# A change to a kernel

A Trainium2 kernel in raw Bass. Each change is traced through the code before it is run; then its result is given, and at the end why.

## The inputs

From the reference program:

~~~python
D_MODEL = 1024
BATCH = 1
SEQ = 512
DEPTH = 1
DEC_BATCH = 8
DEC_SEQ = 16
PAST_LEN = 512
CHUNK = 64
Q_BLOCK = 128
H_ATT = 8
HEAD_DIM = 64
D_ATT = H_ATT * HEAD_DIM
H_SSD = 8
SSD_HEAD_DIM = 64
D_SSD = H_SSD * SSD_HEAD_DIM
SSD_GROUPS = 2
HEADS_PER_GROUP = H_SSD // SSD_GROUPS
SSD_STATE = 64
CONV_W = 4
CONV_DIM = D_SSD + 2 * SSD_GROUPS * SSD_STATE
D_IN = 3 * D_ATT + D_SSD + CONV_DIM + H_SSD
N_KEYS = 128
N_EXPERTS = N_KEYS * N_KEYS
PEER_HEADS = 8
PEER_TOPK = 16
PEER_QDIM = 128
PEER_HALF = PEER_QDIM // 2
PEER_BLOCK = 256
EPS = 1e-6
kernel_name = "hybrid_stickbreak_ssd_peer_stream_step"
_drawn_inputs = setup_inputs
def setup_inputs(seed: int = 0) -> dict:
    key = jax.random.key(seed)
    ks = jax.random.split(key, 32)
    f32 = jnp.float32
    def nrm(k, shape, scale):
        return jax.random.normal(k, shape, f32) * scale
    L = DEPTH
    dt0 = jnp.exp(jax.random.uniform(ks[20], (L, H_SSD), f32, np.log(1e-3), np.log(1e-1)))
    return {
        "x_prompt": nrm(ks[0], (BATCH, SEQ, D_MODEL), 1.0),
        "x_sample": nrm(ks[1], (DEC_BATCH, DEC_SEQ, D_MODEL), 1.0),
        "c_prompt": nrm(ks[2], (BATCH, D_MODEL), 1.0),
        "c_sample": nrm(ks[3], (DEC_BATCH, D_MODEL), 1.0),
        "cache_k": nrm(ks[4], (L, DEC_BATCH, PAST_LEN, H_ATT, HEAD_DIM), 1.0),
        "cache_v": nrm(ks[5], (L, DEC_BATCH, PAST_LEN, H_ATT, HEAD_DIM), 1.0),
        "state_ssm": nrm(ks[6], (L, DEC_BATCH, H_SSD, SSD_HEAD_DIM, SSD_STATE), 0.5),
        "state_conv": nrm(ks[7], (L, DEC_BATCH, CONV_W - 1, CONV_DIM), 1.0),
        "w_ada": nrm(ks[8], (L, D_MODEL, 6 * D_MODEL), 0.5 * D_MODEL ** -0.5),
        "b_ada": nrm(ks[9], (L, 6 * D_MODEL), 0.01),
        "g_pre_mix": 1.0 + nrm(ks[10], (L, D_MODEL), 0.05),
        "g_post_mix": 1.0 + nrm(ks[11], (L, D_MODEL), 0.05),
        "g_pre_ffn": 1.0 + nrm(ks[12], (L, D_MODEL), 0.05),
        "g_post_ffn": 1.0 + nrm(ks[13], (L, D_MODEL), 0.05),
        "w_in": nrm(ks[14], (L, D_MODEL, D_IN), D_MODEL ** -0.5),
        "conv_w": nrm(ks[15], (L, CONV_W, 1, CONV_DIM), CONV_W ** -0.5),
        "conv_b": nrm(ks[16], (L, CONV_DIM), 0.01),
        "dt_bias": dt0 + jnp.log(-jnp.expm1(-dt0)),
        "a_log": jnp.log(jax.random.uniform(ks[17], (L, H_SSD), f32, 1.0, 16.0)),
        "d_skip": 1.0 + nrm(ks[18], (L, H_SSD), 0.05),
        "g_attn_norm": 1.0 + nrm(ks[19], (L, D_ATT), 0.05),
        "g_ssd_norm": 1.0 + nrm(ks[21], (L, D_SSD), 0.05),
        "w_out": nrm(ks[22], (L, D_ATT + D_SSD, D_MODEL), (D_ATT + D_SSD) ** -0.5),
        "w_pq": nrm(ks[23], (L, D_MODEL, PEER_HEADS * PEER_QDIM), D_MODEL ** -0.5),
        "sub_keys": nrm(ks[24], (L, 2, N_KEYS, PEER_HALF), PEER_HALF ** -0.5),
        "u_tab": nrm(ks[25], (L, N_EXPERTS, D_MODEL), D_MODEL ** -0.5),
        "v_tab": nrm(ks[26], (L, N_EXPERTS, D_MODEL), D_MODEL ** -0.5),
    }
def setup_inputs(seed=0):
    import zlib
    import numpy as np
    out = dict(_drawn_inputs(seed))
    spreads = {}
    factors = {'g_post_ffn': 3.926, 'conv_b': 3.235}
    for name, (base, spread) in spreads.items():
        noise = np.random.default_rng([zlib.crc32(name.encode()), seed]).standard_normal(out[name].shape)
        drawn = base * np.exp(spread * noise) if base else spread * noise
        out[name] = __import__('jax').numpy.asarray(drawn.astype(out[name].dtype))
    for name, factor in factors.items():
        out[name] = (out[name] * factor).astype(out[name].dtype)
    return out
~~~

## The kernel

This version passes the check below. Parts that the changes do not touch are left out, as marked.

~~~python
from contextlib import ExitStack, contextmanager
import numpy as np
import concourse.bass as bass
from concourse import mybir
F32 = mybir.dt.float32
F32R = mybir.dt.float32r
BF16 = mybir.dt.bfloat16
U32 = mybir.dt.uint32
ALU = mybir.AluOpType
ACT = mybir.ActivationFunctionType
AX = mybir.AxisListType.X
ds = bass.ds
P = 128
D = 1024
KD = D // P
SEQ = 512
NSEQ, LSEQ = 8, 16
NT = 5
TOK = NT * P
HALF = TOK // 2
PAST = 512
H, HD = 8, 64
NCOND = 1 + NSEQ
ADA = 6 * D
CW = 4
SEGP = CW - 1 + SEQ
SEGS = CW - 1 + LSEQ
CONVW = SEGP + NSEQ * SEGS
CONVO = CONVW - (CW - 1)
# ... lines 30 to 35 left out
def next_at(nc):
    return -(-nc.sbuf_base // 32) * 32
# ... lines 38 to 43 left out
ATT_W, ATT_S = 2560, 4 * (PAST + LSEQ)
class Constants:
# ... lines 46 to 53 left out
    def fill(self, pool):
# ... lines 55 to 70 left out
        for v in blocks:
            keep(v, ALU.is_ge, 0, [[-LSEQ, NSEQ], [0, LSEQ]], 1)
        pool.wait_ge(built, self.n_built)
        for v in blocks:
            keep(v, ALU.is_ge, LSEQ - 1, [[LSEQ, NSEQ], [0, LSEQ]], -1)
# ... lines 76 to 84 left out
def condition_chunk(pe, m, out, w):
    for k in range(KD):
        j = k % NQ
        mm = pe.matmul(out[CPAD * j:CPAD * (j + 1), :], m.silu_c[:, k, :], w[:, k, :], start=(k < NQ), stop=(k >= KD - NQ))
    return mm
def condition_columns(pe, m, colp, row, half):
    for j in range(2):
        for k in range(4 * half, 4 * half + 4):
            at = (j * KD + k) * NCOND
            mm = pe.matmul(colp[:, at:at + NCOND], row[:, 2 * j + half, (k % 4) * P:(k % 4 + 1) * P], m.sel[:, 0:NCOND],
                           start=True, stop=True)
    return mm
def take_columns(dve, m, colp, bcol, gcol, which, half, scaled):
    ks = slice(4 * half, 4 * half + 4)
# ... lines 99 to 105 left out
def ada_chunk(T, n):
    return T["w_ada"][n] if isinstance(n, int) else T["w_ada"][ds(n, 1)].rearrange("a p k n -> (a p) k n")
class SplitRing:
    def __init__(self, sem, name, blocks, sb=None, memory=None):
# ... lines 110 to 117 left out
    def load(self, eng, n, s, first=False):
        if not first:
            eng.wait_ge(self.high_done, n - 1)
            eng.wait_ge(self.low_done, n - 1)
        src = self.blocks[n] if isinstance(n, int) else self.blocks[ds(n, 1)].rearrange("a p k c -> (a p) k c")
        eng.dma_start(self.raw[:, s, :, :], src).then_inc(self.came[s], 16)
# ... lines 124 to 127 left out
def column_products(nc, sem, ps, name, ring, n_blocks, src, high, low, sink, ahead=None):
    acc = ps(name + "_acc", [P, 2, 2, 512])
    made, taken = sem(name + "_made"), sem(name + "_taken")
    src_high, src_low = sem(name + "_src_high"), sem(name + "_src_low")
    with nc.Block() as block:
        @block.sync
        def _(sp):
            if ahead is not None:
                ahead(sp)
            with sp.Fori(1, n_blocks // 2) as i:
                for s in range(2):
                    ring.load(sp, i * 2 + s, s)
        @block.vector
        def _(dve):
            def split(n, s, first=False):
                dve.wait_ge(ring.came[s], 16 if first else n * 8 + (16 - 8 * s))
                if not first:
                    dve.wait_ge(made, n - 1)
# ... lines 146 to 148 left out
            for k in range(KD if src is not None else 0):
                dve.tensor_copy(high[:, k, :], src[:, k, :]).then_inc(src_high, 1)
                dve.wait_ge(src_high, k + 1)
                dve.tensor_tensor(low[:, k, :], src[:, k, :], high[:, k, :].bitcast(F32), ALU.subtract
# ... lines 153 to 158 left out
        def _(pe):
            def blk(n, s, first=False):
# ... lines 161 to 163 left out
                for k in range(KD):
                    if first and s == 0 and src is not None:
# ... lines 166 to 171 left out
                mm.then_inc(made, 1)
# ... lines 173 to 178 left out
        def _(act):
            sink(act, acc, made, taken)
class Front:
    def __init__(self, nc, m, sem, sb, ps):
# ... lines 183 to 189 stand in the diff
        room_at = next_at(nc)
        sb("front_room", [P, 2 * KD * 512])
        self.junk = at("junk1", low_at, [P, 2, D])
        self.wa = [at("wa0", m.oN_at, [P, KD, 512]), at("wa1", m.vz_at, [P, KD, 512]),
                   at("wa2_", room_at, [P, KD, 512]), at("wa3_", room_at + 4 * KD * 512, [P, KD, 512])]
        raw_at = [m.oN_at, m.oN_at + 4 * VZ_AT[1], room_at + 4 * KD * 512, room_at + 4 * KD * (512 + 256)]
        self.raw = [at(f"w_vz{c}", raw_at[c], [P, KD, VZ[c]]) for c in range(4)]
        self.raw_low = [at(f"w_vz_low{c}", raw_at[c], [P, KD, VZ[c]], F32R) for c in range(4)]
        self.raw_high = [at(f"w_vz_high{c}", self.hT_at + (c % 2) * 4 * KD * VZ[0], [P, KD, VZ[c]], F32R) for c in range(4)]
        self.xpad = at("xpad", room_at, [P, 6, CONVW])
        self.acc = ps("proj_acc", [P, 2, 2, 512])
def front(nc, m, T, sem, sb, ps, x, constants):
    NCH, NB = 2 * D // 512, 14
    ORDER = (0, 2, 1, 3)
    f = Front(nc, m, sem, sb, ps)
    ring, high, low, dst, xpad, acc, wa = f.ring, f.high, f.low, f.hT, f.xpad, f.acc, f.wa
    ring.blocks = T["w_cols"]
# ... lines 207 to 213 stand in the diff
    colp, cacc = ps("mod_col_ps", [P, 512]), ps("mod_ps", [P, 2, 512])
    small_in, wa_in = sem("mod_small_in"), [sem(f"wa_in{s}") for s in range(NCH)]
    x_in = [sem(f"x_in{t}") for t in range(NT)]
    rows_in, pads_in = [sem(f"w_vz_in{c}") for c in range(4)], sem("pads_in")
    padded, sel_done, silu_done = sem("mod_padded"), sem("mod_sel"), sem("mod_silu")
    chunk_done, row_done, col_done, scaled = sem("mod_chunk"), sem("mod_row"), sem("mod_cols"), sem("mod_scaled")
# ... lines 220 to 222 left out
    made, taken = sem("proj_made"), sem("proj_taken")
    w_high, w_low = sem("w_vz_high_done"), sem("w_vz_low_done")
    vz_made, vz_taken = sem("vz_made"), sem("vz_taken")
    zeroed, conv, conv_silu = sem("pad_zero"), sem("conv_step"), sem("conv_silu")
# ... lines 227 to 232 stand in the diff
        @block.sync
        def _(eng):
            def rows(c):
# ... lines 236 to 239 left out
            for i, n in enumerate(ORDER):
                eng.dma_start(wa[i][:, :, :], T["w_ada"][n]).then_inc(wa_in[i], 16)
            for n in range(2):
                ring.load(eng, n, n, True)
            eng.wait_ge(chunk_done, NCH)
            for c in range(4):
                rows(c)
            for j in range(6):
                eng.dma_start(by_seq(xpad[:, j, SEGP:])[:, :, 0:CW - 1], T["state_conv"][:, j]).then_inc(pads_in, 16)
# ... lines 249 to 252 left out
            for g in range(2):
                eng.dma_start(m.d_col[64 * g:64 * g + 64, :], T["d_skip"][g].partition_broadcast(64)).then_inc(pads_in, 16)
            with eng.Fori(1, NB // 2) as i:
                for s in range(2):
# ... lines 257 to 262 stand in the diff
                eng.dma_start(T["conv_out"][:, j, 0, :], xpad[:, j, SEGP - (CW - 1):SEGP]).then_inc(conv_out, 16)
                eng.dma_start(T["conv_out"][:, j, 1:NCOND, :], by_seq(xpad[:, j, SEGP:])[:, :, SEGS - (CW - 1):]
                              ).then_inc(conv_out, 16)
            for t in range(NT):
# ... lines 267 to 270 left out
        def _(pool):
            pool.memset(m.silu_c[:, :, :], 0.0).then_inc(padded, 1)
            pool.memset(m.sel[:, :], 0.0).then_inc(padded, 1)
            constants.fill(pool)
            pool.wait_ge(mean, 1)
            pool.tensor_tensor(m.rstd[:, :], m.stat[:, :], m.mhalf[:, 0:NT], ALU.pow).then_inc(rstd, 1)
            for n in range(2):
# ... lines 278 to 283 stand in the diff
            act.dma_start(bcol[:, :, :], T["b_cols"][:, 0:2, :]).then_inc(small_in, 16)
            act.dma_start(gcol[:, :], T["g_pre_mix"]).then_inc(small_in, 16)
            act.wait_ge(small_in, 48)
            act.wait_ge(padded, 1)
# ... lines 288 to 293 left out
            for k in range(KD):
                act.wait_ge(turned, k + 1)
                act.copy(dst[:, k, 0:SEQ], pr[:, k % 2, :])
                act.copy(dst[:, k, SEQ:], sa[:, k % 2, 0:P]).then_inc(shifted, 1)
# ... lines 298 to 300 left out
            for q in range(2):
                act.wait_ge(applied, 6 * q + 6)
                for k in range(4 * q, 4 * q + 4):
                    act.copy(high[:, k, :], dst[:, k, :]).then_inc(src_high, 1)
            with act.Fori(0, 4) as i:
                for s in range(2):
                    act.wait_ge(made, i * 2 + (s + 1))
                    act.copy(m.qkT[:, ds(i * 2 + s, 1), :].rearrange("p a (h n) -> p (a h) n", h=2),
                             acc[:, s, :, 0:HALF]).then_inc(taken, 1)
            for n in range(8, NB):
                s, j = n % 2, n - 8
                act.wait_ge(made, n + 1)
                act.copy(xpad[:, j, CW - 1:CW - 1 + HALF], acc[:, s, 0, 0:HALF])
                act.copy(xpad[:, j, CW - 1 + HALF:SEGP], acc[:, s, 1, 0:SEQ - HALF])
                act.copy(by_seq(xpad[:, j, SEGP:])[:, :, CW - 1:], by_seq(acc[:, s, 1, SEQ - HALF:HALF])).then_inc(taken, 1)
            def take(c, t):
                i = c * NT + t
                out, half = (m.vN, c) if c < 2 else (m.zN, c - 2)
                act.wait_ge(vz_made, i + 1)
# ... lines 320 to 332 left out
            for j in range(6):
                act.wait_ge(conv, 18 + j + 1)
                act.activation(m.xc[:, j, 0:CONVO], m.xc[:, j, 0:CONVO], ACT.Silu).then_inc(conv_silu, 1)
# ... lines 336 to 339 left out
        def _(pe):
            def chunk(i):
                pe.wait_ge(wa_in[i], 16)
                if i >= 2:
                    pe.wait_ge(row_done, i - 1)
                condition_chunk(pe, m, cacc[:, i % 2, :], wa[i][:, :, :]).then_inc(chunk_done, 1)
# ... lines 346 to 367 left out
            for i in range(1, NCH):
                chunk(i)
                if i % 2:
                    pe.wait_ge(row_done, i + 1)
                    condition_columns(pe, m, colp, row, i // 2).then_inc(col_done, 1)
            pe.wait_ge(shifted, KD)
            for half in range(2):
                for s in range(2):
# ... lines 376 to 378 left out
                    if half:
                        mm.then_inc(made, 1)
            with pe.Fori(1, NB // 2) as i:
                for s in range(2):
                    pe.wait_ge(ring.low_done, i * 2 + (s + 1))
                    pe.wait_ge(taken, i * 2 + (s - 1))
                    products(s, range(KD)).then_inc(made, 1)
            pe.wait_ge(taken, NB)
            for c in range(4):
                pe.wait_ge(w_low, c + 1)
                for t in range(NT):
# ... lines 390 to 397 left out
                    mm.then_inc(vz_made, 1)
        @block.vector
        def _(dve):
# ... lines 401 to 404 left out
            def take_row(i):
                dve.wait_ge(chunk_done, i + 1)
                dve.tensor_copy(row[:, ORDER[i], :], cacc[:, i % 2, :]).then_inc(row_done, 1)
            def modulate(q):
# ... lines 409 to 412 left out
                for k in range(4 * q, 4 * q + 4):
                    dve.tensor_scalar(dst[:, k, 0:SEQ], dst[:, k, 0:SEQ], m.scale[:, 0, k, 0:1], m.shift[:, 0, k, 0:1],
                                      ALU.mult, ALU.add).then_inc(applied, 1)
                for step, v, op in ((0, m.scale, ALU.mult), (1, m.shift, ALU.add)):
                    if step:
                        dve.wait_ge(applied, 6 * q + 5)
                    sample = dst[:, 4 * q:4 * q + 4, SEQ:].rearrange("p k (b i) -> p k b i", b=NSEQ)
                    dve.tensor_tensor(sample, sample, spread(v[:, 0, 4 * q:4 * q + 4, 1:NCOND], 3, LSEQ), op
                                      ).then_inc(applied, 1)
            def lows(q):
                for k in range(4 * q, 4 * q + 4):
                    dve.wait_ge(src_high, k + 1)
                    dve.tensor_tensor(low[:, k, :], dst[:, k, :], high[:, k, :].bitcast(F32), ALU.subtract
                                      ).then_inc(src_low, 1)
            def split_rows(c):
                dve.wait_ge(rows_in[c], 16)
                if c >= 2:
                    dve.wait_ge(vz_made, NT * (c - 1))
# ... lines 431 to 441 left out
            dve.wait_ge(small_in, 48)
# ... lines 443 to 451 left out
            with dve.Fori(1, NB // 2) as i:
                for s in range(2):
                    n = i * 2 + s
                    dve.wait_ge(ring.came[s], n * 8 + (16 - 8 * s))
                    dve.wait_ge(made, n - 1)
# ... lines 457 to 460 left out
            dve.wait_ge(zeroed, 1)
            dve.wait_ge(pads_in, 16 * 12)
            dve.wait_ge(taken, NB)
            for w in range(CW):
                for j in range(6):
                    src = xpad[:, j, w:w + CONVO]
                    if w:
                        dve.wait_ge(conv, (w - 1) * 6 + j + 1)
                        dve.scalar_tensor_tensor(m.xc[:, j, 0:CONVO], src, conv_w[:, j, w:w + 1], m.xc[:, j, 0:CONVO],
                                                 ALU.mult, ALU.add).then_inc(conv, 1)
                    else:
                        dve.tensor_scalar(m.xc[:, j, 0:CONVO], src, conv_w[:, j, 0:1], conv_b[:, j:j + 1],
# ... lines 473 to 483 left out
            dve.scalar_tensor_tensor(m.dtA[:, :, :], m.dt[:, :, :], -1.0, spread(a8[:, :], 1, NT), ALU.mult, ALU.mult
                                     ).then_inc(dt_step, 1)
def scan(nc, m, T, sem, sb, ps):
# ... lines 487 to 501 stand in the diff
    W = sb("W", [P, 2, H, P])
# ... lines 503 to 511 stand in the diff
    rows = ps("scan_rows", [P, H, P])
    xsP, yd, yo, S = (ps(n, [P, 512]) for n in ("scan_xs", "scan_yd", "scan_yo", "scan_S"))
# ... lines 514 to 520 stand in the diff
    state_step, y_step = sem("state_step"), sem("y_step")
    st_in, st_out, masked = sem("ssm_in"), sem("ssm_out_sem"), sem("scan_masked")
# ... lines 523 to 529 stand in the diff
        return v[64 * g:64 * g + 64, :, g * 256:(g + 1) * 256]
    with nc.Block() as block:
        @block.sync
        def _(eng):
            def load(n):
# ... lines 535 to 545 stand in the diff
            for j, at in enumerate(GATE_AT):
                eng.dma_start(ba[CPAD * j:CPAD * j + NCOND, :], T["b_ada"][at:at + 512].partition_broadcast(NCOND)
                              ).then_inc(small_in, 16)
            for n in range(2, NCH):
                load(n)
# ... lines 551 to 553 left out
            eng.wait_ge(state_step, 1 + 4 * NP)
            for g in range(2):
                r = slice(64 * g, 64 * g + 64)
                eng.dma_start(T["ssm_out"][r, 0, :], state[r, g * 256:(g + 1) * 256]).then_inc(st_out, 16)
            eng.wait_ge(gates_added, 1)
            for j in range(NQ):
                eng.dma_start(T["gates"][j // 2, :, j % 2 * 512:(j % 2 + 1) * 512], gate_rows[CPAD * j:CPAD * j + NCOND, :]
                              ).then_inc(gates_out, 16)
            eng.wait_ge(gates_out, 16 * NQ)
            eng.wait_ge(st_out, 64)
# ... lines 564 to 588 stand in the diff
            pool.memset(m.att_keep_s[:, :], 1.0).then_inc(hide_made, 1)
            pool.tensor_scalar(m.att_corner[:, :], m.later[:, 0, :], -1.0, -FAR, ALU.add, ALU.mult).then_inc(hide_made, 1)
            pool.wait_ge(hide_made, 4)
            for g, t in ATT_AT:
# ... lines 593 to 595 left out
            pool.memset(m.att_keep_s[:, PAST + LSEQ - 1:ATT_S:PAST + LSEQ], 0.0).then_inc(hide_made, 1)
        @block.tensor
        def _(pe):
            def chunk(n):
                pe.wait_ge(wa_in[n % 2], n // 2 * 16 + 16)
                if n:
                    pe.wait_ge(row_done, n)
                condition_chunk(pe, m, ada[:, :], wa[:, n % 2, :, :]).then_inc(chunk_done, 1)
            def decays(p):
                w, t = (1 if sampled(p) else 0), ORDER[p]
                if p:
                    pe.wait_ge(x_ready, 3 * p)
                    pe.wait_ge(w_ready, p)
                pe.matmul(cs[:, 0:H], m.upto[:, w, :], dtA[:, t, :], start=True, stop=True)
                pe.matmul(cs[:, H:], m.later[:, w, :], dtA[:, t, :], start=True, stop=True).then_inc(cum_made, 1)
# ... lines 611 to 617 left out
                                       start=False, stop=(h == hs + 3))
                if sampled(p):
                    for h in range(H):
# ... lines 621 to 627 stand in the diff
                for j in range(4):
                    pe.transpose(xsP[:, j * P:(j + 1) * P], column(p, j), m.ident[:, :])
                pe.transpose(bP, column(p, 4), m.ident[:, :]).then_inc(cb_made, 1)
            def outputs(p):
# ... lines 632 to 634 left out
                pe.wait_ge(skip_ready, 4)
# ... lines 636 to 639 left out
                for j in range(4):
                    pe.matmul(yd[:, j * P:(j + 1) * P], column(p, j), skip[:, j, :], start=(j == 0), stop=False)
                    for h in (2 * j, 2 * j + 1):
                        pe.matmul(yd[:, h * HD:(h + 1) * HD], W[:, s, h, :], xdt[:, s, h, :], start=False, stop=(h == H - 1))
                if sampled(p):
                    pe.wait_ge(masked, 3)
                    pe.wait_ge(st_in, 32)
                    for b in range(NSEQ):
                        mm = pe.matmul(yo[:, :], CTm[:, b * P:(b + 1) * P], sst[:, b, :], start=(b == 0), stop=(b == NSEQ - 1))
                    mm.then_inc(y_made, 1)
                else:
                    pe.wait_ge(state_step, 1 + 4 * prompts(p))
                    if p > ORDER.index(NP):
                        pe.wait_ge(s_taken, 2 * NSEQ)
                    pe.matmul(yo[:, :], column(p, 5), state[:, :], start=True, stop=True)
                    pe.matmul(S[:, :], Bn[:, s, :], xdte[:, s, :, :].rearrange("p h d -> p (h d)"),
                              start=True, stop=True).then_inc(y_made, 1)
            def sample_states(p):
                pe.wait_ge(bm_ready, 1)
                pe.wait_ge(x_ready, 3 * p + 3)
                pe.wait_ge(state_step, 1 + 4 * prompts(p))
# ... lines 661 to 684 left out
            pe.wait_ge(row_done, NCH)
            condition_columns(pe, m, ada, row[:, 2:6, :], 0)
            condition_columns(pe, m, ada, row[:, 2:6, :], 1).then_inc(col_done, 1)
            outputs(4)
            pe.wait_ge(scaled, 6)
            for j, n in enumerate((0, 1, 6, 7)):
                mm = pe.matmul(ada[CPAD * j:CPAD * (j + 1), :], m.sel[:, :], row[:, n, :], start=True, stop=True)
            mm.then_inc(gates_made, 1)
        @block.scalar
        def _(act):
            act.preload_act_table_set("natural_log_exp_and_others")
            for p in range(NT):
# ... lines 697 to 706 left out
                if p >= 2 and sampled(p - 2):
                    act.wait_ge(aged, 2)
                elif p >= 2:
                    act.wait_ge(state_step, 1 + 4 * prompts(p - 2) + 2)
                last = ends if sampled(p) else rows[:, :, P - 1:P]
# ... lines 712 to 719 left out
        def _(dve):
            for j in range(4):
                dve.tensor_scalar(skip[:, j, :], m.ident[:, :], m.d_col[:, j:j + 1], None, ALU.mult).then_inc(skip_ready, 1)
            def take_row(n):
                dve.wait_ge(chunk_done, n + 1)
                dve.tensor_copy(row[:, n, :], ada[:, :]).then_inc(row_done, 1)
            def decays(p):
# ... lines 727 to 731 left out
                dve.tensor_tensor(xdt[:, s, :, :], xs, spread(m.dt[:, ORDER[p], :], 2, HD), ALU.mult).then_inc(x_ready, 1)
# ... lines 733 to 738 left out
                for g in range(2):
                    hs = slice(4 * g, 4 * g + 4)
                    op = dve.tensor_tensor(W[:, s, hs, :], W[:, s, hs, :], spread(cb[:, g, :], 1, 4), ALU.mult)
                op.then_inc(w_ready, 1)
                if sampled(p):
                    dve.wait_ge(x_ready, 3 * p + 2)
                    dve.tensor_tensor(Bm[:, :, :], spread(Bn[:, s, :], 1, NSEQ), spread(m.same[:, 0:P:LSEQ], 2, P),
                                      ALU.mult).then_inc(bm_ready, 1)
            def outputs(p):
                s, t = p % 2, ORDER[p]
                by_head = lambda v: v.rearrange("p (h d) -> p h d", h=H)
                out = m.oN[:, t, 512:]
# ... lines 751 to 754 left out
                halves = [(slice(64 * g, 64 * g + 64), g) for g in range(2)]
                dve.wait_ge(cdec_done, p + 1)
                if sampled(p):
                    for r, g in halves:
                        st = own(sst, g).rearrange("p b (k d) -> p b k d", k=4)
                        by_seq = cdec[r, s, 4 * g:4 * g + 4, :].rearrange("p k b -> p b k")
                        dve.tensor_tensor(st, st, spread(by_seq, 3, HD), ALU.mult).then_inc(aged, 1)
                else:
                    done = 1 + 4 * prompts(p)
                    if p:
                        dve.wait_ge(state_step, done)
                    for r, g in halves:
                        st = state[r, g * 256:(g + 1) * 256].rearrange("p (k d) -> p k d", k=4)
                        dve.tensor_tensor(st, st, spread(cdec[r, s, 4 * g:4 * g + 4, 0], 2, HD), ALU.mult).then_inc(state_step, 1)
                    for r, g in halves:
                        cols = slice(g * 256, (g + 1) * 256)
                        dve.wait_ge(state_step, done + 1 + g)
                        dve.tensor_tensor(state[r, cols], state[r, cols], S[r, cols], ALU.add).then_inc(state_step, 1)
                dve.wait_ge(y_step, 3 * p + 2)
                dve.tensor_tensor(out, out, m.zN[:, t, :], ALU.mult).then_inc(y_step, 1)
            def sample_states():
                dve.wait_ge(aged, 2)
                for b in range(NSEQ):
                    dve.wait_ge(s_made, b + 1)
                    for g in range(2):
                        r, cols = slice(64 * g, 64 * g + 64), slice(g * 256, (g + 1) * 256)
                        dve.tensor_tensor(sst[r, b, cols], sst[r, b, cols], Spair[b % 2][r, cols], ALU.add
                                          ).then_inc(s_taken, 1)
            dve.wait_ge(state_step, 1)
# ... lines 784 to 802 left out
            dve.wait_ge(small_in, 16 * (2 + NQ))
            take_columns(dve, m, ada, bcol, gcol, 1, 0, scaled)
            take_columns(dve, m, ada, bcol, gcol, 1, 1, scaled)
            outputs(4)
            dve.wait_ge(gates_made, 1)
            dve.tensor_tensor(gate_rows[:, :], ada[:, :], ba[:, :], ALU.add).then_inc(gates_added, 1)
def attend(nc, m, T, sem, sb, psctx):
    NP, NU, NB = 4, 6, 4
    SC = HD ** -0.5
    WP, WS, KS = ATT_W, ATT_S, PAST + LSEQ
# ... lines 813 to 821 left out
    seen16, hide16 = sb("att_seen16", [P, LSEQ]), sb("att_hide16", [P, LSEQ])
    by_head, half = sb("att_by_head", [P, H]), sb("att_half", [P, 2])
    spare = m.xc[:, :, :].rearrange("p j c -> p (j c)")
# ... lines 825 to 835 left out
    zeroed, q_ready = sem("att_zeroed"), sem("past_q_ready")
# ... lines 837 to 843 left out
    with psctx() as ps, nc.Block() as block:
        zP, tP, oP = ps("att_zP", [P, WP]), ps("att_tP", [P, 2, 512]), ps("att_oP", [P, 512])
        @block.sync
        def _(sp):
# ... lines 848 to 851 left out
            def load_new(u):
                for b in batch(u):
                    sp.dma_start(vnew[0:LSEQ, b % NB, :], m.vN[b * LSEQ:(b + 1) * LSEQ, NP, :]).then_inc(vnew_in, 16)
# ... lines 855 to 869 left out
            for u in (NP, NP + 1):
# ... lines 871 to 874 left out
                for b in batch(u):
                    sp.dma_start(m.oN[b * LSEQ:(b + 1) * LSEQ, NP, 0:512].rearrange("q (h d) -> q h d", h=H),
                                 T["past_o"][:, b, :].rearrange("(h q) d -> q h d", h=H)).then_inc(m.sampled_back, 16)
        @block.gpsimd
        def _(pool):
            pool.memset(spare[:, 2048:3072], 0.0).then_inc(zeroed, 1)
            pool.wait_ge(zeroed, 1)
            for g in range(2):
                r = slice(64 * g, 64 * g + 64)
                if g:
                    pool.wait_ge(q_ready, g)
                pool.tensor_copy(qB[r, :, :, g, :], m.qkT[r, 0:4, SEQ:TOK].rearrange("p k (b q) -> p k b q", b=NSEQ)).then_inc(q_ready, 1)
        @block.tensor
        def _(pe):
            def scores(u):
                if u:
                    pe.wait_ge(z_taken, u if u <= NP else NP + 2)
                if u < NP:
                    for g, t in ((0, 1), (0, 3), (1, 3), (0, 2), (1, 2), (0, 0), (1, 0), (1, 1)):
                        at, r, n = segments[g, t], slice(64 * g, 64 * g + 64), (t + 1) * P
                        if (g, t) == (1, 1):
                            pe.wait_ge(shared_bank, u + 1)
                        mm = pe.matmul(zP[:, at:at + n], m.qkT[r, u, t * P:(t + 1) * P], m.qkT[r, 4 + u, 0:n],
# ... lines 898 to 901 left out
                else:
                    pe.wait_ge(q_ready, 2)
                    for b in batch(u):
# ... lines 905 to 910 left out
                        for k in range(4):
                            at = NB * PAST + s * LSEQ
                            mm = pe.matmul(zP[32 * k:32 * k + 32, at:at + LSEQ], q(k),
                                           m.qkT[:, 4 + k, SEQ + b * LSEQ:SEQ + (b + 1) * LSEQ], start=True, stop=True)
                    mm.then_inc(z_made, 1)
            def turn(u):
                w = z[u % 3]
                pe.wait_ge(w_done, u + 1)
                for n in range(NG):
# ... lines 920 to 932 left out
                    else:
                        for s in range(NB):
                            mm = pe.transpose(bank[0:LSEQ, s * P:(s + 1) * P], w[:, s * KS + PAST:(s + 1) * KS], m.ident[:, :])
# ... lines 936 to 943 left out
            def outputs(u):
# ... lines 945 to 949 left out
                if u < NP:
                    for j in range(4):
                        for g in range(2):
                            n, at = turned_at[g, j]
# ... lines 954 to 980 left out
        def _(act):
# ... lines 982 to 993 left out
            for u in range(NU):
                act.wait_ge(arg_done, u + 1)
                act.activation(z[u % 3][:, 0:width(u)], z[u % 3][:, 0:width(u)], ACT.Exp).then_inc(w_done, 1)
                for n in range(NG):
# ... lines 998 to 1001 left out
                    if u >= NP and n == NB:
                        act.copy(wT[0:LSEQ, n, :], tP[0:LSEQ, c % 2, :]).then_inc(t_taken, 1)
# ... lines 1004 to 1061 left out
class Residual:
    def __init__(self, sem, sb, name, base, g_post, gate, keep, gates, post=None):
# ... lines 1064 to 1067 left out
    def load(self, sp, T):
        sp.dma_start(self.post[:, :], self.g_post.partition_broadcast(P)).then_inc(self.came, 16)
        sp.dma_start(self.gates[:, 0, :], T["gates"][self.gate, 0].partition_broadcast(P)).then_inc(self.came, 16)
        for b in range(NSEQ):
            sp.dma_start(self.gates[b * LSEQ:(b + 1) * LSEQ, 1, :],
                         T["gates"][self.gate, b + 1].partition_broadcast(LSEQ)).then_inc(self.came, 16)
        for t in range(NT):
            sp.dma_start(self.keep[t], self.base[t * P:(t + 1) * P, :]).then_inc(self.base_in[t], 16)
def mix(nc, m, T, sem, sb, psctx, wide):
# ... lines 1077 to 1093 left out
    turned, taken, made = sem("mix_turned"), sem("mix_taken"), sem("mix_made")
# ... lines 1095 to 1099 left out
    with psctx() as ps, nc.Block() as block:
# ... lines 1101 to 1129 left out
        def _(pe):
# ... lines 1131 to 1137 left out
            def products(t):
# ... lines 1139 to 1147 left out
                mm.then_inc(made, 1)
# ... lines 1149 to 1169 left out
        def _(act):
            written = {}
            def square(src, n, at, done, count):
                if n in written:
                    act.wait_ge(*written[n])
                act.activation(junk[:, n, 0:src.shape[-1]], src, ACT.Square, accum_out=at).then_inc(done, 1)
# ... lines 1176 to 1187 left out
            for t in range(NT):
                act.wait_ge(made, t + 1)
# ... lines 1190 to 1198 left out
            act.copy(m.oN[:, NT - 1, :].rearrange("p (k c) -> p k c", k=KD), tP[:, :, :]).then_inc(rows_taken, 1)
        @block.vector
        def _(dve):
# ... lines 1202 to 1211 left out
            def take_turned(t):
                dve.wait_ge(turned, t + 1)
                if t >= 2:
                    dve.wait_ge(made, t - 1)
                dve.tensor_tensor(oT[:, t % 2, :, :], tP[:, :, :], spread(g[:, :], 2, P), ALU.mult).then_inc(taken, 1)
            def h2_scale(t):
# ... lines 1218 to 1225 left out
                else:
                    for k in range(KD):
                        by_seq = lambda u: u[:, k, :].rearrange("p (b i) -> p b i", b=NSEQ)
# ... lines 1229 to 1279 left out
    def sink(act, acc, made, taken):
        with act.Fori(0, 4) as i:
            for s in range(2):
                act.wait_ge(made, i * 2 + (s + 1))
# ... lines 1284 to 1287 left out
HT = 32
NHT = SEQ // HT
GB = 4
# ... lines 1291 to 1296 left out
NGAT = 4
# ... lines 1298 to 1309 left out
def experts(nc, m, T, sem, sb, psctx, wide):
# ... lines 1311 to 1343 left out
    setup, zeroed, keys_in = sem("route_setup"), sem("route_zeroed"), sem("keys_in")
# ... lines 1345 to 1359 left out
    tile_made, gate_ready, squared, mean_done, root_done, stepped, added, stored = (
        sem("res2_" + n) for n in ("made", "gate", "sq", "mean", "root", "step", "added", "stored"))
    TAIL = (0, NT - 1) + tuple(range(1, NT - 1))
    NA, NB, NCC = 5 * NG + 1, 5 * H + 3, 12
# ... lines 1364 to 1372 left out
    with psctx() as ps:
# ... lines 1374 to 1377 left out
        with nc.Block() as block:
            @block.gpsimd
            def _(pool):
# ... lines 1381 to 1384 left out
                pool.memset(skb[:, :, :], 0.0).then_inc(zeroed, 1)
# ... lines 1386 to 1423 left out
            def _(sp):
# ... lines 1425 to 1428 left out
                def load_g(g, par):
                    at = slice(g * GB * HT, (g + 1) * GB * HT) if isinstance(g, int) else ds(g * (GB * HT), GB * HT)
                    sp.dma_start(gr[:, par, :, :], Glayout[:, :, at]).then_inc(g_in[par], 16)
# ... lines 1432 to 1442 left out
                sp.wait_ge(zeroed, 1)
# ... lines 1444 to 1572 left out
            def _(act):
# ... lines 1574 to 1600 left out
                act.copy(h2S, m.oN[:, ND, :]).then_inc(h2_rows, 1)
# ... lines 1602 to 1608 left out
                for r in range(1, NT):
                    for n in range(top_block(r), step_block(r, 0)):
                        at = n - top_block(r)
                        if r == 1 and at == 2:
                            weigh(0)
                        if at == TOPB[r] - 3:
                            weigh(r)
                        if at == TOPB[r] - 1:
# ... lines 1617 to 1619 left out
                        if r == 1 and at == 0:
# ... lines 1621 to 1661 left out
            def _(dve):
# ... lines 1663 to 1727 left out
                def dots(n):
                    for k in range(n * PER_STEP, (n + 1) * PER_STEP):
                        row = rows[:, k % NGAT, :]
                        dve.wait_ge(u_row[k % NGAT], 16 * (k // NGAT + 1))
                        dve.tensor_tensor_reduce(row, row, h2S, 1.0, 0.0, ALU.mult, ALU.add, slot_h[:, k:k + 1]
# ... lines 1733 to 1772 left out
                def add_row(k):
                    row, c = rows[:, k % NGAT, :], k % 2
                    dve.wait_ge(v_row[k % NGAT], 16 * (k // NGAT + 1))
                    if k < 2:
                        dve.tensor_scalar(own[:, c, :], row, slot_a[:, k:k + 1], None, ALU.mult).then_inc(row_used, 1)
                    else:
                        dve.wait_ge(row_used, k - 1)
                        dve.scalar_tensor_tensor(own[:, c, :], row, slot_a[:, k:k + 1], own[:, c, :], ALU.mult, ALU.add
# ... lines 1781 to 1824 left out
def program(nc, T):
    with ExitStack() as whole:
        def sem(name):
            return nc.alloc_semaphore(name=name)
# ... lines 1829 to 1831 left out
        def sb(name, shape, dt=F32):
            return whole.enter_context(nc.sbuf_tensor(name, shape, dt))
# ... lines 1834 to 1841 left out
        m.stat, m.rstd = sb("stat", [P, NT]), sb("rstd", [P, NT])
        m.oN_at = next_at(nc)
        m.oN = sb("oN", [P, NT, D])
        with sbctx() as s2:
# ... lines 1846 to 1854 stand in the diff
            with sbctx() as s3, psctx() as pp:
                front(nc, m, T, sem, s3, pp, x, constants)
            m.att_hide, m.att_keep = s2("att_hide", [P, ATT_W], BF16), s2("att_keep", [P, ATT_W], BF16)
            m.att_keep_s, m.att_corner = s2("att_keep_s", [P, ATT_S], BF16), s2("att_corner", [P, P])
# ... lines 1859 to 1863 left out
        with sbctx() as s1:
            wide = Wide(nc, s1)
            m.u = SplitRing(sem, "u", T["uT"], s1)
            m.h2h_at = next_at(nc)
            m.h2h = s1("h2h", [P, KD, TOK], F32R)
            m.h2l_at = next_at(nc)
            m.h2l = s1("h2l", [P, KD, TOK], F32R)
            m.qhT_at = next_at(nc)
# ... lines 1872 to 1883 left out
SCRATCH = dict(gates=[2, NCOND, D], G=[NHT, P, NKEY, HT], HG=[NKEY, P, SEQ], x1=[TOK, D], past_o=[P, NSEQ, HD])
def layout(x_prompt, x_sample, c_prompt, c_sample, cache_k, cache_v, state_ssm, state_conv, w_ada, b_ada, g_pre_mix,
# ... lines 1886 to 1896 left out
    return dict(
        x=np.concatenate([x_prompt.reshape(SEQ, D), x_sample.reshape(P, D)]),
# ... lines 1899 to 1916 left out
def unlayout(r):
# ... lines 1918 to 1922 left out
    return (c(y[:SEQ]).reshape(1, SEQ, D), c(y[SEQ:]).reshape(NSEQ, LSEQ, D),
            c(k[:SEQ]).reshape(1, 1, SEQ, H, HD), c(v[:SEQ]).reshape(1, 1, SEQ, H, HD), c(ssm[None, :1]), c(conv[None, :1]),
            c(k[SEQ:]).reshape(1, NSEQ, LSEQ, H, HD), c(v[SEQ:]).reshape(1, NSEQ, LSEQ, H, HD), c(ssm[None, 1:]),
            c(conv[None, 1:]))
def build(nc):
    T = {}
    for name, shape in INS.items():
        T[name] = nc.dram_tensor("in_" + name, shape, F32, kind="ExternalInput").ap()
    for name, shape in OUTS.items():
        T[name] = nc.dram_tensor("out_" + name, shape, F32, kind="ExternalOutput").ap()
    for name, shape in SCRATCH.items():
        T[name] = nc.dram_tensor("scratch_" + name, shape, F32).ap()
# ... lines 1935 to 1943 left out
~~~

## The check

Each version is built for the chip and then run in the instruction-level simulator with its race detector on. The run must end, and the outputs must be finite and agree with the reference within bounds. A version can fail by a data race, a semaphore race, a deadlock, NaN or inf, wrong values, a read of memory that it has not written, or a refusal by the build. The simulator fills memory that was never written with NaN and refuses most reads of bytes that still belong to an earlier tile.

## Change 1, to the kernel above

~~~diff
--- before.py
+++ after.py
@@ -183,7 +183,9 @@
         at = lambda name, offset, shape, dt=F32: nc.alloc_sbuf_tensor_at(name, shape, dt, offset=offset)
         self.hT_at = next_at(nc)
         self.hT = sb("hT", [P, KD, TOK])
+        m.chunk_at = next_at(nc)
         self.ring = SplitRing(sem, "proj_w", None, sb)
+        self.first_chunk = at("mod2_first", m.chunk_at, [P, KD, 512])
         self.high = sb("hT_high", [P, KD, TOK], F32R)
         low_at = next_at(nc)
         self.low = sb("hT_low", [P, KD, TOK], F32R)
@@ -207,7 +209,7 @@
     pr, sa = acc[:, 0, :, :], acc[:, 1, :, :]
     bank = acc[:, :, :, :].rearrange("p a b n -> p (a b) n")
     cT = sb("cT", [P, KD, NCOND])
-    row = sb("mod_row", [P, NCH, 512])
+    row = nc.alloc_sbuf_tensor_at("mod_row", [P, NCH, 512], F32, offset=m.xc_at)
     gcol, bcol = sb("gcol", [P, KD]), sb("bcol", [P, 2, KD])
     conv_w, conv_b, dt_bias = sb("conv_w", [P, 6, CW]), sb("conv_b", [P, 6]), sb("dt_bias", [P, H])
     a8, sp = sb("a8", [P, H]), sb("sp_tmp", [P, NT * H])
@@ -227,6 +229,8 @@
     dt_step, dt_act = sem("dt_step"), sem("dt_act")
     conv_out, m.outs_done = sem("conv_out_done"), sem("kv_out_done")
     m.outs_count = 16 * (1 + NT)
+    m.chunk_in = [sem(f"wa2_in{s}") for s in range(2)]
+    staged = sem("scan_staged")
     flat = lambda v: v[:, :, :].rearrange("p t h -> p (t h)")
     by_seq = lambda v: v.rearrange("p (b i) -> p b i", b=NSEQ)
     with nc.Block() as block:
@@ -257,6 +261,8 @@
                     ring.load(eng, i * 2 + s, s)
             eng.wait_ge(taken, 8)
             eng.dma_start(T["kT_out"], m.qkT[:, 4:8, :]).then_inc(m.outs_done, 16)
+            eng.wait_ge(made, NB)
+            eng.dma_start(f.first_chunk[:, :, :], ada_chunk(T, 4)).then_inc(m.chunk_in[0], 16)
             eng.wait_ge(taken, NB)
             eng.wait_ge(pads_in, 16 * 12)
             for j in range(6):
@@ -278,6 +284,24 @@
                 ring.split_low(pool, n, n)
             pool.wait_ge(chunk_done, NCH)
             pool.memset(xpad[:, :, 0:CW - 1], 0.0).then_inc(zeroed, 1)
+            pool.wait_ge(zeroed, 1)
+            pool.wait_ge(vz_made, 2 * NT)
+            pool.memset(m.CTg[:, :, :, :], 0.0).then_inc(zeroed, 1)
+            pool.wait_ge(zeroed, 2)
+            pool.wait_ge(conv_silu, 6)
+            for g in range(2):
+                r = slice(64 * g, 64 * g + 64)
+                if g:
+                    pool.wait_ge(staged, g)
+                pool.tensor_copy(m.CTg[r, 0:NT - 1, g, :], m.xc[r, 5, 0:SEQ].rearrange("p (t n) -> p t n", t=NT - 1)
+                                 ).then_inc(staged, 1)
+            pool.wait_ge(staged, 2)
+            for j in range(6):
+                pool.tensor_copy(by_seq(m.xs_t(j)), by_seq(m.xc[:, j, SEGP:])[:, :, 0:LSEQ]).then_inc(staged, 1)
+            for g in range(2):
+                r = slice(64 * g, 64 * g + 64)
+                pool.wait_ge(staged, 8 + g)
+                pool.tensor_copy(m.CTg[r, NT - 1, g, :], m.xs_t(5)[r, :]).then_inc(staged, 1)
         @block.scalar
         def _(act):
             act.dma_start(cT[:, :, :], T["cT"]).then_inc(small_in, 16)
@@ -487,15 +511,18 @@
     NCH = 4 * D // 512
     NP = NT - 1
     ORDER = (0, NP) + tuple(range(1, NP))
+    CTm = sb("CTm", [P, NSEQ * (P + LSEQ)])
+    sb("scan_room", [P, (m.chunk_at - next_at(nc)) // 4])
+    assert next_at(nc) == m.chunk_at
     wa, ba = sb("wa2", [P, 2, KD, 512]), sb("ba2", [P, 512])
     row, gcol, bcol = sb("mod_row2", [P, NCH, 512]), sb("gcol2", [P, KD]), sb("bcol2", [P, 2, KD])
     gate_rows = sb("gate_rows", [P, 512])
-    small_in, wa_in = sem("mod2_small_in"), [sem(f"wa2_in{s}") for s in range(2)]
+    small_in, wa_in = sem("mod2_small_in"), m.chunk_in
     chunk_done, row_done, col_done = sem("mod2_chunk"), sem("mod2_row"), sem("mod2_cols")
     scaled, gates_out = sem("mod2_scaled"), sem("gates_out")
     ba_zero, gates_made, gates_added = sem("ba2_zero"), sem("gates_made"), sem("gates_added")
     GATE_AT = (2 * D, 2 * D + 512, 5 * D, 5 * D + 512)
-    xs_t = sb("xt", [P, 6, P])
+    xs_t, CTg = m.xs_t, m.CTg
     dtA = m.dtA
     skip = sb("skip", [P, 4, P])
     ncum, grow = sb("ncum", [P, 2, H]), sb("grow", [P, 2, 2, H])
@@ -503,9 +530,7 @@
     Bn = sb("Bn", [P, 2, P])
     xdt, xdte = sb("xdt", [P, 2, H, HD]), sb("xdte", [P, 3, H, HD])
     state = sb("state", [P, 512])
-    CTg = sb("CTg", [P, NT, 2, P])
     cdec = sb("cdec", [P, 2, H, NSEQ])
-    CTm = sb("CTm", [P, NSEQ * (P + LSEQ)])
     Bm = sb("Bm", [P, NSEQ, P])
     sst = sb("sst", [P, NSEQ, 512])
     misc, ada = ps("scan_misc", [P, 512]), ps("mod2_ps", [P, 512])
@@ -514,7 +539,7 @@
     cs, cb, bP = misc[:, 0:16], misc[:, 16:272].rearrange("p (g t) -> p g t", g=2), misc[:, 272:400]
     ends = yd[:, 0:H * NSEQ].rearrange("p (h b) -> p h b", h=H)
     Spair = (S, yo)
-    staged, cleared, skip_ready = sem("scan_staged"), sem("scan_cleared"), sem("skip_ready")
+    skip_ready = sem("skip_ready")
     cum_made, rows_made, cb_made, y_made = sem("cum_made"), sem("rows_made"), sem("cb_made"), sem("y_made")
     ncum_done, grow_done, dec_done, cdec_done = sem("ncum_done"), sem("grow_done"), sem("dec_done"), sem("cdec_done")
     w_ready, x_ready = sem("w_ready"), sem("x_ready")
@@ -523,7 +548,7 @@
     bm_ready, hide_made = sem("bm_ready"), sem("att_hide_made")
     s_made, s_taken, aged = sem("S_made"), sem("S_taken"), sem("sst_aged")
     sampled = lambda p: ORDER[p] == NP
-    column = lambda p, j: xs_t[:, j, :] if sampled(p) else m.xc[:, j, ORDER[p] * P:(ORDER[p] + 1) * P]
+    column = lambda p, j: xs_t(j) if sampled(p) else m.xc[:, j, ORDER[p] * P:(ORDER[p] + 1) * P]
     after = lambda p: 2 if sampled(p) else p % 2
     prompts = lambda p: sum(1 for n in range(p) if not sampled(n))
     def own(v, g):
@@ -535,11 +560,10 @@
                 if n >= 2:
                     eng.wait_ge(chunk_done, n - 1)
                 eng.dma_start(wa[:, n % 2, :, :], ada_chunk(T, 4 + n)).then_inc(wa_in[n % 2], 16)
-            load(0)
+            load(1)
             eng.wait_ge(masked, 2)
             for g in range(2):
                 eng.dma_start(own(sst, g), T["state_ssm"][64 * g:64 * g + 64]).then_inc(st_in, 16)
-            load(1)
             eng.dma_start(gcol[:, :], T["g_pre_ffn"]).then_inc(small_in, 16)
             eng.dma_start(bcol[:, :, :], T["b_cols"][:, 3:5, :]).then_inc(small_in, 16)
             eng.wait_ge(ba_zero, 1)
@@ -564,25 +588,12 @@
             eng.wait_ge(m.outs_done, m.outs_count)
         @block.gpsimd
         def _(pool):
-            def by_group(dst, src, before):
-                for g in range(2):
-                    r = slice(64 * g, 64 * g + 64)
-                    pool.tensor_copy(dst(r, g), src(r)).then_inc(staged, 1)
-                    pool.wait_ge(staged, before + g + 1)
-            pool.memset(CTg[:, :, :, :], 0.0).then_inc(cleared, 1)
-            pool.wait_ge(cleared, 1)
-            by_group(lambda r, g: CTg[r, 0:NP, g, :], lambda r: m.xc[r, 5, 0:SEQ].rearrange("p (t n) -> p t n", t=NP), 0)
-            pool.tensor_copy(xs_t[:, :, :].rearrange("p j (b i) -> p j b i", b=NSEQ),
-                             m.xc[:, :, SEGP:].rearrange("p j (b i) -> p j b i", b=NSEQ)[:, :, :, 0:LSEQ]).then_inc(staged, 1)
+            pool.memset(state[:, :], 0.0).then_inc(state_step, 1)
             pool.memset(sst[:, :, :], 0.0).then_inc(masked, 1)
             pool.memset(CTm[:, :], 0.0).then_inc(masked, 1)
-            pool.memset(state[:, :], 0.0).then_inc(state_step, 1)
-            pool.wait_ge(staged, 3)
-            pool.wait_ge(state_step, 1)
-            by_group(lambda r, g: CTg[r, NP, g, :], lambda r: xs_t[r, 5, :], 3)
             pool.wait_ge(masked, 2)
             diagonal = CTm[:, :].rearrange("p (b x) -> p b x", b=NSEQ)[:, :, 0:LSEQ]
-            pool.tensor_copy(diagonal, xs_t[:, 5, :].rearrange("p (b i) -> p b i", b=NSEQ)).then_inc(masked, 1)
+            pool.tensor_copy(diagonal, xs_t(5).rearrange("p (b i) -> p b i", b=NSEQ)).then_inc(masked, 1)
             pool.memset(ba[:, :], 0.0).then_inc(ba_zero, 1)
             pool.memset(m.att_hide[:, :], CAP).then_inc(hide_made, 1)
             pool.memset(m.att_keep[:, :], 1.0).then_inc(hide_made, 1)
@@ -621,7 +632,6 @@
                         mm = pe.matmul(ends[:, h, :], dtA[:, t, h:h + 1].broadcast_to([P, P]), m.upto[:, 1, LSEQ - 1:P:LSEQ],
                                        start=True, stop=True)
                 mm.then_inc(rows_made, 1)
-                pe.wait_ge(staged, 5 if sampled(p) else 2)
                 pe.wait_ge(ncum_done, p + 1)
                 pe.wait_ge(grow_done, p + 1)
                 pe.matmul(cb, column(p, 4), CTg[:, t, :, :], start=True, stop=True)
@@ -1846,9 +1856,12 @@
             constants = Constants(sem, s2, m)
             m.qkT = s2("qkT", [P, 8, TOK])
             m.silu_c, m.sel = s2("silu_c", [P, KD, CPAD]), s2("sel", [P, CPAD])
+            m.xc_at = next_at(nc)
             m.xc = s2("xc", [P, 6, CONVW])
             m.vz_at = next_at(nc)
             m.vN, m.zN = s2("vN", [P, NT, 512]), s2("zN", [P, NT, 512])
+            m.CTg = m.oN[:, :, 0:2 * P].rearrange("p t (g n) -> p t g n", g=2)
+            m.xs_t = lambda j: m.oN[:, j // 2, (2 + j % 2) * P:(3 + j % 2) * P]
             m.dt, m.dtA = s2("dt", [P, NT, H]), s2("dtA", [P, NT, H])
             m.a_log, m.d_col = s2("a_log", [P, H]), s2("d_col", [P, H // 2])
             x = m.qkT[:, :, :].rearrange("p k t -> p (k t)").rearrange("p (t d) -> p t d", t=NT)
~~~

### Trace

1. Hunks in order.
   - Front records `m.chunk_at` before the ring and overlays `first_chunk` there.
   - `mod_row` moves to `m.xc_at`.
   - `m.chunk_in` and `staged` are created in front.
   - sync gains a wait on `made` and a DMA of ada chunk 4.
   - The pool gains the `CTg`/`xs_t` staging.
   - Scan moves `CTm` first, adds `scan_room` and an assert, and takes `wa_in`, `xs_t` and `CTg` from `m`.
   - `column` calls `xs_t(j)`.
   - sync's `load(0)` goes and `load(1)` comes first.
   - The scan pool loses its staging, and PE loses its `staged` wait.
   - program defines `xc_at`, `CTg` and `xs_t` inside `oN`.

2. `first_chunk`: [P, 8, 512] fp32 is 16384 bytes per partition at the ring's start. Does the ring cover that? Its constructor is left out. `load(n)` waits only for `high_done` and `low_done` at n-1 before refilling a raw slot, while the split waits for `made`. So high and low lie apart from raw. Each is two slots of 8 x 128 floats (14 blocks for 1792 columns), 8192 bytes, so the three make 24576. The chunk falls on raw and the following ring buffer, not on `hT_high`, on this reading.

3. Is the ring dead when the DMA is issued? sync runs `eng.wait_ge(made, NB)` with NB = 14. PE increments `made` for s = 0 and 1 when `half` is 1, then twice in each of 6 trips: 2 + 12 = 14. Each trip waited on `low_done`, so the last splits precede the last products. No ring load follows. The vz products use `hT_high`, `hT_low`, `raw_high` and `raw_low`, elsewhere. The overwrite is ordered.

4. `mod_row`: 4 x 512 x 4 = 8192 bytes over `xc`, which is 6 x 667 x 4 = 16008. `wa1` begins at `vz_at`, past `xc`. `take_row` writes it and `condition_columns` reads it before PE's `wait_ge(shifted, KD)`. The first `xc` write is conv with w = 0, after `dve.wait_ge(taken, NB)`, which depends on ACT, then `made`, then PE instructions issued after those column matmuls; the Trainium skill states that matmuls complete in program order. So row is dead before `xc` is written.

5. Space in `oN`: [P, 5, 1024]. `CTg` takes columns 0:256 of all five tiles. `xs_t(j)` takes tile j//2 and columns 256:384 or 384:512: j = 0 is tile 0 at 256, j = 3 is tile 1 at 384, j = 5 is tile 2 at 384. No two overlap. The scan's output is `m.oN[:, t, 512:]`, disjoint. Attention's printed writes to columns 0:512 come in a later block.

6. Who else holds `oN` in front? `wa0` (chunk done early) and raw_at[0] and raw_at[1], the first two vz weights with their in-place lows. raw 2 and 3 lie in the room. PE issues NT products for each c, so `vz_made` at 10 = 2*NT means c = 0 and 1 are consumed. The pool waits exactly that before `memset(m.CTg...)`. The memset covers only columns 0:256, but the later `xs_t` copies follow the same wait.

7. Pool semaphore values. xpad's memset gives `zeroed` 1 and CTg's gives 2; the pool waits 1, then 2. DVE waits `zeroed` 1, which only the first memset can satisfy, since the second is held behind it. `conv_silu` reaches 6 once every `xc` row is final. For g = 0 the copy gives `staged` 1, g = 1 waits 1 and gives 2; wait 2; six copies give 8; g = 0 waits 8 and gives 9; g = 1 waits 9. The Trainium skill says that consecutive Pool instructions do not order the Q7 cores; here every dependent one has a completion wait anyway.

8. Shapes: `CTg[r, 0:4, g, :]` is [64, 4, 128], and its source is 512 columns as 4 x 128. `by_seq(xc[:, j, 515:])` is 152 = 8 x 19, sliced to 16; the last column is 515 + 133 + 15 = 663, inside CONVO = 664, so conv wrote it. All operands are SBUF, legal for GpSimd.

9. Could the pool's new waits make a cycle? After the xpad memset no printed engine needs the pool in front: low splits from block 2 on are not in the pool's printed body. `vz_made` and `conv_silu` need PE, ACT and DVE, and those need only `zeroed` 1. sync's wait on `made` sits after all ring loads are issued. No cycle appears.

10. Scan addresses. `hT` takes 8 x 640 x 4 = 20480 bytes before `chunk_at`. After front's context ends, att_hide and att_keep take 5120 each, att_keep_s 4 x 528 x 2 = 4224, att_corner 512: 14976. `CTm` is 8 x 144 x 4 = 4608, making 19584. `scan_room` is then 896 bytes, 224 floats, positive and a multiple of 32, so `next_at(nc) == m.chunk_at` holds. Lines 1859 to 1863 are left out; an allocation above 896 bytes there would break it. Totals: front loses 8192 bytes; scan loses 3072 + 5120 for 896.

11. Chunk hand-over. `wa[:, 0]` is `first_chunk`'s bytes in the same [KD, 512] layout, and 4 + 0 is chunk 4. PE's chunk(0) waits `wa_in[0]` at 16, given by the front DMA alone; load(2) waits `chunk_done` 1 and brings 32, which chunk(2) waits for. `load(1)` gives `wa_in[1]` 16 into bytes 16384 further, dead after front. The att memsets and `CTm` lie below `chunk_at`, so none touches the DMA in flight. The read is by another tensor name over bytes really written, ordered by the semaphore.

12. Removed waits. PE's `staged` wait went with the pool's staging. Is the block end enough? Scan's first matmul reads `dtA` from front's last DVE instruction with no semaphore, and the old scan pool read `xc` likewise, so block ends order engines. The diagonal copy waits `masked` 2 and reads `xs_t(5)` from front; PE waits `masked` 3. `state`'s memset moves first, still giving `state_step` 1, which DVE waits for before its own increments. sst's DMA still waits `masked` 2. `cleared` has no printed reader left.

13. Weighing: no printed access is unordered, no count is off, and spaces close. The riskiest new access is the chunk DMA over the ring, closed by `eng.wait_ge(made, NB)` and PE's wait on `wa_in[0]`; next is the CTg memset, closed by `pool.wait_ge(vz_made, 2 * NT)`. What remains is the ring's unprinted size and the 896-byte margin. The forecast is that the check passes.

Verdict before the run: it passes the check (chance of passing: 83 in 100).

### Result

The version read memory that it had not written, or went out of bounds.

~~~text
RuntimeError: Attempt to read data for sbuf tensor wa2 (id: 69) accessed memory that's potentially conflicting with
  - mod2_first_49 (line 183, 
~~~

## Trying a fix

The message, cut after "line 183,", refuses a read through `wa2` (id 69) of bytes held by `mod2_first_49`; line 183 is the `at` lambda. Front's sync fills those bytes through `f.first_chunk`. Scan allocates `wa2` at the same `m.chunk_at`, but `load(0)` is gone, so nothing writes slot 0 through `wa2` before PE's `chunk(0)` reads `wa[:, n % 2, :, :]`. The semaphore orders the bytes; they still belong to `mod2_first`. The removal of `load(0)` with the read left unchanged set this off. A repair has to read chunk 0 through its writer's tensor. This keeps the early load; reloading through `wa2` would lose it. Slot 1 and later chunks are written through `wa2`. The printed `CTg` and `xs_t` copies and reads both use `oN`, so they need no such cure.

~~~diff
--- before.py
+++ after.py
@@ -186,5 +186,5 @@
         m.chunk_at = next_at(nc)
         self.ring = SplitRing(sem, "proj_w", None, sb)
-        self.first_chunk = at("mod2_first", m.chunk_at, [P, KD, 512])
+        m.first_chunk = at("mod2_first", m.chunk_at, [P, KD, 512])
         self.high = sb("hT_high", [P, KD, TOK], F32R)
         low_at = next_at(nc)
@@ -263,5 +263,5 @@
             eng.dma_start(T["kT_out"], m.qkT[:, 4:8, :]).then_inc(m.outs_done, 16)
             eng.wait_ge(made, NB)
-            eng.dma_start(f.first_chunk[:, :, :], ada_chunk(T, 4)).then_inc(m.chunk_in[0], 16)
+            eng.dma_start(m.first_chunk[:, :, :], ada_chunk(T, 4)).then_inc(m.chunk_in[0], 16)
             eng.wait_ge(taken, NB)
             eng.wait_ge(pads_in, 16 * 12)
@@ -612,5 +612,6 @@
                 if n:
                     pe.wait_ge(row_done, n)
-                condition_chunk(pe, m, ada[:, :], wa[:, n % 2, :, :]).then_inc(chunk_done, 1)
+                w = wa[:, n % 2, :, :] if n else m.first_chunk[:, :, :]
+                condition_chunk(pe, m, ada[:, :], w).then_inc(chunk_done, 1)
             def decays(p):
                 w, t = (1 if sampled(p) else 0), ORDER[p]
~~~

`chunk(0)` now reads the bytes through `m.first_chunk`, the tensor that the DMA wrote. `load(2)` takes slot 0 through `wa2` only after `chunk_done` reaches 1, and `chunk(2)` then reads `wa2`. Addresses, counts and space totals stay the same. The remaining risk is a fault that the stop hid, in the staging inside `oN` or in the removed `staged` wait; the printed orderings there hold, so a pass is likely. Chance of passing: 84 in 100.

The patched version passed the check.

The pass confirms that reading chunk 0 through `m.first_chunk` ends the refusal; the patched version was not run on a chip. The patch only quiets the check: bytes, addresses, waits and order stay as they were. It gives up nothing of the change, and the early load of chunk 4 stays. Slot 0 now has two names, the first for n = 0 alone. The printed lines show no other place to mend.

## Why change 1 failed

The deciding rule comes from the check: most reads through one tensor of bytes that belong to an earlier one are refused, whatever semaphore orders them, and this matmul's read was. Before the change, `load(0)` wrote slot 0 through the same tensor that PE read.

In the printed code, only the checker objects to this access. The assert `next_at(nc) == m.chunk_at` gives both names one address, slot 0 has the same 16384-byte layout, and PE waits for the full 16 that the Trainium skill requires for a DMA. Not run on a chip.

The trace in hindsight. Step 11 went wrong. It met the exact pair and closed it: "The read is by another tensor name over bytes really written, ordered by the semaphore." It assumed that equal bytes and a DMA wait were enough, although the check says that the simulator "refuses most reads of bytes that still belong to an earlier tile". The `wa` overlays in front, of which step 6 looked at `wa0`, are written and read under one name: `wa[i]` serves both the DMA and `chunk(i)`.

Step 13 then named this DMA the riskiest access and closed it with waits alone. The recounts hold: 2 + 12 = 14 for `made`, `zeroed` at 2, the last `staged` wait at 9 (the final count is 10), 20480 - 14976 - 4608 = 896 bytes. The patched version passed with all of these unchanged.

To carry over. When a prefetch in one phase fills an overlay that a later phase reads through a newly allocated tensor at the same address, check that reader and writer use the same tensor: this simulator tracks ownership of bytes, so matching address, layout and semaphore do not suffice.
